# A change to a kernel

A Trainium2 kernel in Tile. Each change is traced through the code before it is run; then its result is given, and at the end why.

## The inputs

From the reference program:

~~~python
D_MODEL = 1024
BATCH = 1
SEQ = 2048
DEPTH = 1
DEC_BATCH = 8
DEC_SEQ = 8
PAST_LEN = 8192
PAGE_SIZE = 128
D_MIX = D_MODEL
SSD_HEADS = 8
SSD_HEAD_DIM = 64
SSD_WIDTH = SSD_HEADS * SSD_HEAD_DIM
SSD_GROUPS = 2
SSD_STATE = 64
SSD_CONV = 4
SSD_CONV_DIM = SSD_WIDTH + 2 * SSD_GROUPS * SSD_STATE
SSD_CHUNK = 128
GLA_HEADS = 4
GLA_DK = 32
GLA_DV = 64
GLA_WIDTH = GLA_HEADS * GLA_DV
GLA_RANK = 16
GLA_GATE_NORM = 16.0
GLA_CHUNK = 64
SWA_HEADS = 4
SWA_KV_HEADS = 2
SWA_HEAD_DIM = 64
SWA_WIDTH = SWA_HEADS * SWA_HEAD_DIM
SWA_REP = SWA_HEADS // SWA_KV_HEADS
WINDOW = 128
SWA_BUF = min(WINDOW, PAST_LEN)
REL_BUCKETS = 32
REL_MAX_DIST = 128
PLE_DIM = 256
EPS = 1e-6
IN_SIZES = (SSD_WIDTH, SSD_CONV_DIM, SSD_HEADS,
            GLA_HEADS * GLA_DK, GLA_HEADS * GLA_DK, GLA_WIDTH, GLA_WIDTH, GLA_RANK,
            SWA_WIDTH, SWA_KV_HEADS * SWA_HEAD_DIM, SWA_KV_HEADS * SWA_HEAD_DIM, SWA_WIDTH)
D_IN = sum(IN_SIZES)
kernel_name = 'hybrid_ssd_gla_swa_step'
~~~

The reference program's inputs, by name, type and shape:

~~~text
x_prompt: float32 [1, 2048, 1024]
x_sample: float32 [8, 8, 1024]
state_ssm: float32 [1, 8, 8, 64, 64]
state_conv: float32 [1, 8, 3, 768]
state_gla: float32 [1, 8, 4, 32, 64]
cache_swa_k: float32 [1, 8, 128, 2, 64]
cache_swa_v: float32 [1, 8, 128, 2, 64]
p_prompt: float32 [1, 1, 2048, 256]
p_sample: float32 [1, 8, 8, 256]
rel_bias: float32 [32, 4]
norm_w: float32 [1, 1024]
w_in: float32 [1, 1024, 2840]
conv_w: float32 [1, 4, 768]
conv_b: float32 [1, 768]
dt_bias: float32 [1, 8]
a_log: float32 [1, 8]
d_skip: float32 [1, 8]
ssd_norm_w: float32 [1, 512]
gla_w_gk: float32 [1, 16, 128]
gla_b_gk: float32 [1, 128]
gla_norm_w: float32 [1, 64]
q_norm_w: float32 [1, 64]
k_norm_w: float32 [1, 64]
attn_sinks: float32 [1, 4]
w_out: float32 [1, 1024, 1024]
w_pe: float32 [1, 256, 1024]
w_pg: float32 [1, 1024, 1024]
~~~

## The kernel

This version passes the check below. Parts that the changes do not touch are left out, as marked.

~~~python
from contextlib import ExitStack
from functools import partial
import concourse.bass as bass
import concourse.tile as tile
from concourse import mybir
from concourse._compat import with_exitstack
F32 = mybir.dt.float32
F32R = mybir.dt.float32r
I32 = mybir.dt.int32
BF16 = mybir.dt.bfloat16
AF = mybir.ActivationFunctionType
ALU = mybir.AluOpType
AX = mybir.AxisListType
PSUM = bass.MemoryType.PSUM
# ... lines 15 to 37 left out
class Phase:
    def __init__(self, name, boxes, plan):
        self.name, self.boxes, self.slots = name, boxes, {}
        self.plan = {k: p.split() for part in plan.split(";") for ks, p in [part.split(":")] for k in ks.split()}
    def tile(self, shape, dtype, tag=None, name=None, cap=0):
        key = tag or name
        places = self.plan[key]
        n = size = 1
        for d in shape[1:]:
            n *= int(d)
            size *= getattr(d, "cap", d)
        if dtype == BF16:
            n, size = n // 2, size // 2
        words = (max(size, cap) + 7) // 8 * 8
        s = self.slots.setdefault(key, [0, {}])
        i = s[0] % len(places)
        s[0] += 1
        if i not in s[1]:
            s[1][i] = (self.boxes[places[i]].take(self, words, F32R if dtype == F32R else F32, key), words)
        ap, room = s[1][i]
        assert words <= room, (key, words, room)
        ap = ap[0:shape[0], 0:n]
        if dtype == BF16:
            ap = ap.bitcast(dtype)
        if len(shape) > 2:
            names = "abcdef"[:len(shape) - 1]
            ap = ap.rearrange("p (%s) -> p %s" % (" ".join(names), " ".join(names)),
                              **{c: int(d) for c, d in zip(names[1:], shape[2:])})
        return ap
# ... lines 67 to 72 left out
class Order:
    def __init__(self):
        self.now, self.done, self.dense, self.chains = 0.0, {}, [], []
    def mark(self, key, lat=0.0):
        self.done[key] = self.now + lat
    def unit(self, cost, fn, *needs):
        self.dense.append((cost, fn, needs))
    def chain(self, gen, ready=0.0):
        self.chains.append([gen, ready, 0.0, ()])
# ... lines 82 to 94 left out
    def run(self):
        dense = self.dense[::-1]
# ... lines 97 to 112 left out
def hybrid_step(ctx: ExitStack, tc: tile.TileContext, I, C, O):
    nc = tc.nc
    od = Order()
    PE, V, A, G, SP = nc.tensor, nc.vector, nc.scalar, nc.gpsimd, nc.sync
    SEQ = I["x_prompt"].shape[1]
    NT = SEQ // 128
    NB = SEQ // 256
    SB = min(1, NB - 1)
# ... lines 121 to 135 left out
    const = ctx.enter_context(tc.tile_pool(name="const", bufs=1))
    wp = ctx.enter_context(tc.tile_pool(name="wp", bufs=3))
    stg = ctx.enter_context(tc.tile_pool(name="stg", bufs=2))
    up = ctx.enter_context(tc.tile_pool(name="up", bufs=2))
    wpB = ctx.enter_context(tc.tile_pool(name="wpB", bufs=2))
    room = ctx.enter_context(tc.tile_pool(name="room", bufs=1))
    boxes = {f"B{i}": Box(wpB, "w", 16384) for i in range(2)}
    for tag, size in (("Y0", 17920), ("Y1", 16384), ("Y2", 16384), ("X6", 8192), ("X7", 4096), ("X8", 4096), ("X9", 12288)):
        boxes[tag] = Box(room, tag, size)
# ... lines 145 to 149 left out
    psF = ctx.enter_context(tc.tile_pool(name="psF", bufs=2, space=PSUM))
    psT = ctx.enter_context(tc.tile_pool(name="psT", bufs=2, space=PSUM))
    psM = ctx.enter_context(tc.tile_pool(name="psM", bufs=3, space=PSUM))
    psU = ctx.enter_context(tc.tile_pool(name="psU", bufs=1, space=PSUM))
    def mps(shape, name):
        return psM.tile(shape, F32, tag="m", name=name)
    def cload(src, shape, name, dt=F32):
        t = const.tile(shape, dt, name=name)
        SP.dma_start(out=t, in_=src)
        return t
    def mm(out, lhsT, rhs, start=True, stop=True):
        PE.matmul(out, lhsT=lhsT, rhs=rhs, start=start, stop=stop)
    def tr(out, in_, idn):
        PE.transpose(out, in_, idn)
# ... lines 164 to 166 left out
    def split(src3, hi, lo, scale=1.0, raw=None, eng=V):
        nk, ncol = hi.shape[1], hi.shape[2]
        hk = max(1, 1024 // ncol) if raw is None else nk
        for k0 in range(0, nk, hk):
            k1 = min(nk, k0 + hk)
            if nk > hk or raw is None:
                raw = stg.tile([128, hk, ncol], F32, tag="raw", name="raw")
# ... lines 174 to 183 left out
        def f(k0, k1):
            return [(slice(0, 128), slice(d, d + n), slice(0, k1 - k0),
                     dram(w, k0 * 128 * ld + c, [[ld, 128], [128 * ld, k1 - k0], [1, n]])) for d, c, n in groups]
# ... lines 187 to 189 left out
    def wslot(src3, scale=1.0, pools=(wp, wp)):
        hi, lo = wide(pools[0]), wide(pools[1])
# ... lines 192 to 205 left out
    def dense(ps, pairs):
        n = len(pairs)
        for i, (lh, ll, rh, rl) in enumerate(pairs):
            mm(ps, lh, rh, i == 0, False)
            mm(ps, lh, rl, False, False)
            mm(ps, ll, rh, False, i == n - 1)
    def dense_F(ps, w, m, uh, ul):
        hi, lo = w
        s = slice(m * 128, m * 128 + 128)
        dense(ps, [(hi[:, k, s], lo[:, k, s], uh[:, k, :], ul[:, k, :]) for k in range(8)])
    def dense_T(ps, w, uh, ul, c0, rows):
        hi, lo = w
# ... lines 218 to 223 left out
        tt, c0, rows = tiles_of(b)[i]
        xt = g2.tile([128, 1024], F32, tag="xt", name="xt")
        SP.dma_start(out=xt[:rows], in_=x_s if tt == NT else x_p[128 * tt:128 * tt + 128])
# ... lines 227 to 231 left out
        A.activation(out=jk[:rows], in_=xt[:rows], func=AF.Square, scale=1.0 / 32.0, accum_out=ss[:rows])
        s2 = g2.tile([128, 1], F32, tag="s2", name="s2")
        G.tensor_scalar(out=s2[:rows], in0=ss[:rows], scalar1=EPS, scalar2=None, op0=ALU.add)
        rs = g2.tile([128, 1], F32, tag="rs", name="rs")
        G.tensor_tensor(out=rs[:rows], in0=s2[:rows], in1=mhalf[:rows, 0:1], op=ALU.pow)
        V.scalar_tensor_tensor(out=xt[:rows], in0=xt[:rows], scalar=rs[:rows, 0:1], in1=nwr[:rows],
                               op0=ALU.mult, op1=ALU.mult)
# ... lines 239 to 252 left out
                    pt = mps([128, 4, 128], "pt") if b == 0 else psU.tile([128, 4, 128], F32, tag="u", name="pt")
# ... lines 254 to 282 left out
    ident = const.tile([128, 128], F32, name="ident")
# ... lines 284 to 293 left out
    split(wsrc(w_in, D_IN, [(0, 2056, 16), (16, 1280, 8)]), wg_h[:, :, 256:280], wg_l[:, :, 256:280],
          raw=gk.tile([128, 8, 24], F32, name="raw24"))
    split(wsrc(w_in, D_IN, [(0, 1544, 256)]), wg_h[:, 0:4, 0:256], wg_l[:, 0:4, 0:256])
    load_x(0, 1)
    raw = stg.tile([128, 4, 256], F32, tag="raw", name="raw")
    for k, eng in ((4, G), (6, V)):
        split(wsrc(w_in[128 * k:128 * k + 256], D_IN, [(0, 1544, 256)]), wg_h[:, k:k + 2, 0:256], wg_l[:, k:k + 2, 0:256],
              raw=raw[:, k - 4:k - 2], eng=eng)
# ... lines 302 to 305 left out
    for k in range(0, 8, 2):
        split(wsrc(w_in[128 * k:128 * k + 256], D_IN, [(0, 1288, 256)]), w_qk[:, 0, k:k + 2], w_qk[:, 1, k:k + 2],
              raw=raw6[:, k:k + 2] if k < 6 else raw2, eng=(G, V)[k // 2 % 2])
# ... lines 309 to 313 left out
    SP.dma_start(out=wgk, in_=I["gla_w_gk"].rearrange("l r c -> (l r) c"))
    bgk = gk.tile([128, 1], F32, name="bgk")
    SP.dma_start(out=bgk, in_=dram(I["gla_b_gk"], 0, [[1, 128], [1, 1]]))
    gnw = gk.tile([128, 1], F32, name="gnw")
    for j in range(2):
        SP.dma_start(out=gnw[64 * j:64 * j + 64], in_=dram(I["gla_norm_w"], 0, [[1, 64], [1, 1]]))
    rmask = gk.tile([128, 320], F32, name="rmask")
    SP.dma_start(out=rmask, in_=C["rmask"])
    bd64 = gk.tile([128, 128], F32, name="bd64")
    SP.dma_start(out=bd64, in_=C["bd64"])
    sel8 = const.tile([64, 8], F32, name="sel8")
    SP.dma_start(out=sel8, in_=C["sel8"])
# ... lines 326 to 335 left out
    SP.dma_start(out=sg0, in_=dram(I["state_gla"], 0, [[64, 128], [128 * 64, 8], [1, 64]]))
# ... lines 337 to 339 left out
        SP.dma_start(out=relb, in_=I["rel_bias"])
        oneh = gk.tile([32, 384], F32, name="oneh")
        SP.dma_start(out=oneh, in_=C["onehot"])
        negm = gk.tile([128, 384], F32, name="negm")
        SP.dma_start(out=negm, in_=C["negmask"])
# ... lines 345 to 350 left out
        SP.dma_start(out=tv_d.rearrange("h p j -> p h j"), in_=tv)
# ... lines 352 to 358 left out
        A.activation(out=qs[b], in_=pq, func=AF.Copy, scale=float(32 ** -0.5))
# ... lines 360 to 369 left out
        tt, c0, rows = tiles_of(b)[i]
# ... lines 371 to 373 left out
        A.activation(out=vt[:rows], in_=pT[:rows, 0:256], func=AF.Copy)
        g = g2.tile([128, 16], F32, tag="gl", name="gl")
        V.tensor_copy(g[:rows], pT[:rows, 256:272])
        V.tensor_tensor(out=dt_all[:rows, tt, :], in0=pT[:rows, 272:280], in1=dtb[:rows], op=ALU.add)
# ... lines 378 to 383 left out
    def fcost(b):
        return 3.3 if b == SB else 2.62
# ... lines 386 to 397 left out
        for (tt, c0, rows), g in zip(tl, gl):
# ... lines 399 to 402 left out
        py = mps([128, n], "py")
        mm(py, wgk, glT)
        ab = g2.tile([128, n], F32, tag="ab", name="ab")
        A.activation(out=ab, in_=py, func=AF.Abs, bias=bgk[:, 0:1])
        g = g2.tile([128, n], F32, tag="g", name="g")
        V.tensor_scalar(out=g, in0=py, scalar1=bgk[:, 0:1], scalar2=0.0, op0=ALU.add, op1=ALU.min)
        A.activation(out=ab, in_=ab, func=AF.Exp, scale=-1.0)
        A.activation(out=ab, in_=ab, func=AF.Ln, bias=1.0)
        G.tensor_tensor(out=g, in0=g, in1=ab, op=ALU.subtract)
        bt = g2.tile([128, n], F32, tag="bt", name="bt")
        V.tensor_tensor_scan(out=bt, data0=rmask[:, :n], data1=g, initial=0.0, op0=ALU.mult, op1=ALU.add)
        eb = g2.tile([128, n], F32, tag="eb", name="eb")
        A.activation(out=eb, in_=bt, func=AF.Exp, scale=1.0 / 16.0)
        ke = g
        A.activation(out=ke, in_=bt, func=AF.Exp, scale=-1.0 / 16.0)
        kd = ab
        v3 = bt[:, 0:256].rearrange("p (c t) -> p c t", t=64)
        G.tensor_tensor(out=kd[:, 0:256].rearrange("p (c t) -> p c t", t=64),
                        in0=v3[:, :, 63:64].to_broadcast([128, 4, 64]), in1=v3, op=ALU.subtract)
# ... lines 422 to 425 left out
        A.activation(out=kd, in_=kd, func=AF.Exp, scale=1.0 / 16.0)
        V.tensor_tensor(out=kd, in0=kd, in1=k, op=ALU.mult)
        V.tensor_tensor(out=ke, in0=ke, in1=k, op=ALU.mult)
# ... lines 429 to 436 left out
    def gla_b(b):
# ... lines 438 to 443 left out
        for i, (tt, c0, rows) in enumerate(tl):
# ... lines 445 to 453 left out
        for i, (tt, c0, rows) in enumerate(tl):
# ... lines 455 to 486 left out
        po = mps([128, 2, 256], "po")
        halves = [(j, slice(64 * j, 64 * j + 64)) for j in range(2)]
# ... lines 489 to 497 left out
        if n > 256:
            yield 0.6, 0
            po = mps([128, 2, 64], "pos")
# ... lines 501 to 510 left out
        for po, c0, w in parts:
# ... lines 512 to 519 left out
        for tt, c0, rows in tl:
# ... lines 521 to 557 left out
        SP.dma_start(out=sink, in_=dram(I["attn_sinks"], 0, [[0, 128], [1, 4]]))
# ... lines 559 to 566 left out
        V.tensor_scalar(out=qnw, in0=qnw, scalar1=0.125, scalar2=None, op0=ALU.mult)
# ... lines 568 to 572 left out
        SP.dma_start(out=knr, in_=dram(I["k_norm_w"], 0, [[0, 128], [0, 2], [1, 64]]))
        smr = k1.tile([128, 4, 8], F32, name="smr")
        SP.dma_start(out=smr, in_=C["smr"])
# ... lines 576 to 582 left out
        tt, c0, rows = tiles_of(b)[i]
# ... lines 584 to 587 left out
        A.activation(out=sq[:rows].rearrange("p a d -> p (a d)"), in_=pT[:rows, 0:384], func=AF.Square, scale=0.125)
        ms = k2.tile([128, 6], F32, tag="ms", name="ms")
        V.tensor_reduce(out=ms[:rows], in_=sq[:rows], axis=AX.X, op=ALU.add)
        G.tensor_scalar(out=ms[:rows], in0=ms[:rows], scalar1=EPS, scalar2=None, op0=ALU.add)
        rs = k2.tile([128, 6], F32, tag="rs", name="rs")
        G.tensor_tensor(out=rs[:rows], in0=ms[:rows], in1=mhalf[:rows, 0:6], op=ALU.pow)
# ... lines 594 to 597 left out
        V.tensor_tensor(out=qk[:rows, 4:6], in0=pT[:rows, 256:384].rearrange("p (g d) -> p g d", g=2),
                        in1=bc(rs[:rows, 4:6], 2, 64), op=ALU.mult)
        vv = k0.tile([64, 128], F32, name="vvs") if tt == NT else k3.tile([128, 128], F32, tag="vv", name="vv")
        A.activation(out=vv[:rows], in_=pT[:rows, 384:512], func=AF.Copy)
# ... lines 602 to 624 left out
        for hi, lo, src_, w in ((qh, ql, pq[:, 0:2], "qnw"), (kh, kl, pq[:, 2], "knw")):
# ... lines 626 to 629 left out
    def softmax(L, mx, sk, parts, nh, K):
        nm = k2.tile([128, 4], F32, tag="nm", name="nm")
        V.tensor_scalar(out=nm[:, :nh], in0=mx[:, :nh], scalar1=-1.0, scalar2=None, op0=ALU.mult)
        es = k2.tile([128, 4], F32, tag="es", name="es")
        V.tensor_tensor(out=es[:, :nh], in0=sk, in1=mx[:, :nh], op=ALU.subtract)
        A.activation(out=es[:, :nh], in_=es[:, :nh], func=AF.Exp)
# ... lines 636 to 638 left out
        V.tensor_tensor(out=sm[:, :nh], in0=sm[:, :nh], in1=es[:, :nh], op=ALU.add)
        V.reciprocal(out=sm[:, :nh], in_=sm[:, :nh])
        for h in range(nh):
            V.tensor_scalar(out=L[:, h], in0=L[:, h], scalar1=sm[:, h:h + 1], scalar2=None, op0=ALU.mult)
    def swa_tile(tt):
# ... lines 644 to 650 left out
        mx = k2.tile([128, 4], F32, tag="mx", name="mx")
# ... lines 652 to 667 left out
            pt = mps([128, 4, 128], "ptp")
# ... lines 669 to 674 left out
        po = mps([128, 2, 128], "po")
# ... lines 676 to 679 left out
        A.activation(out=ys, in_=po, func=AF.Copy)
# ... lines 681 to 688 left out
    def swa_sample():
# ... lines 690 to 696 left out
        A.activation(out=qF, in_=pq[:, 0:2, 0:64], func=AF.Copy, scale=wc["qnw"][:, 0:1])
        kF = k0.tile([128, 64], F32, name="kFs")
        V.tensor_scalar(out=kF, in0=pq[:, 2, 0:64], scalar1=wc["knw"][:, 0:1], scalar2=None, op0=ALU.mult)
        vv = vvs[tt]
        kn = k0.tile([64, 2, 64], F32, tag="sq", cap=384, name="kns")
        V.tensor_tensor(out=kn, in0=qks[tt][0:64, 4:6], in1=wc["knr"][0:64], op=ALU.mult)
# ... lines 703 to 708 left out
        SP.dma_start(out=kc, in_=dram(I["cache_swa_k"], 0, [[128, 128], [128 * 128, 8], [1, 128]]))
# ... lines 710 to 728 left out
        mx = k0.tile([128, 4], F32, name="mxs")
# ... lines 730 to 754 left out
        po = mps([128, 8, 2, 8], "pos")
# ... lines 756 to 798 left out
    def qkv_units(b):
        for i, (tt, c0, rows) in enumerate(tiles_of(b)):
            s = place[tt]
            need = [("kF", tile_at[s - 2])] if s >= 2 else ["wqkv"]
# ... lines 803 to 816 left out
    def swa_tiles(odd):
        for tt in range(odd, NT, 2):
            yield from swa_tile(tt)
    od.chain(swa_tiles(0))
    od.chain(swa_tiles(1))
    od.chain(swa_sample())
    od.chain(every(swa_end))
    s0 = s1 = s2p = Phase("S", boxes, """ones dta acT tail dec cw cb_ dsk snw alog nea af ef xrs:Y0; halo:Y0 Y0; xr4 xr5:Y0; xr0:X7;
        xr1 xr2 xr3:X8; sones afs:Y0; xc:Y0 X9; par2 cdp decs:Y0; sst0 sst1 sst2 sst3 cio:Y1; S0s:Y1 Y1; ab:Y2 Y2; zs rr:Y2;
        ea xdt cbm:X6; xdl:X9; BT:X6 X9; th:X6 X7; S:X9 X9""")
    sc = {}
    def s_prelude():
        yield 1.5, 1.0, ("end", min(SB + 1, NB - 1))
        NH = (NT + 1) * 8
        NP = NT * 8
        ones = s1.tile([128, 128], F32, name="ones")
        G.memset(ones, 1.0)
        sones = s1.tile([64, 64], F32, name="sones")
        SP.dma_start(out=sones, in_=C["sones"])
        cw = s1.tile([128, 6, 4], F32, name="cw")
        for k in range(4):
# ... lines 838 to 845 stand in the diff
        snw = s1.tile([128, 4], F32, name="snw")
# ... lines 847 to 852 stand in the diff
        dtw = s1.tile([128, 4, NH], F32, tag="xrs", cap=544, name="dtw")
        ee, sx, s2_, ac = (dtw[:, i] for i in range(4))
        A.activation(out=ee, in_=dtf, func=AF.Abs)
        A.activation(out=ee, in_=ee, func=AF.Exp, scale=-1.0)
        V.tensor_scalar(out=sx, in0=ee, scalar1=2.0, scalar2=None, op0=ALU.add)
        V.reciprocal(out=sx, in_=sx)
        V.tensor_tensor(out=sx, in0=sx, in1=ee, op=ALU.mult)
        V.tensor_tensor(out=s2_, in0=sx, in1=sx, op=ALU.mult)
# ... lines 861 to 866 left out
        dta = s1.tile([128, NT + 1, 8], F32, name="dta")
        V.scalar_tensor_tensor(out=dta, in0=dt_all, scalar=-1.0, in1=bc(nea, 1, NT + 1), op0=ALU.mult, op1=ALU.mult)
        dtaf = dta.rearrange("p t h -> p (t h)")
        yield 0.8, 12.0
        acT = s1.tile([128, NT + 1, 8], F32, name="acT")
        tail = s1.tile([128, NT + 1, 8], F32, name="tail")
        dec = s1.tile([128, NT, 4], F32, name="dec")
        pc = mps([128, NP], "pc")
        mm(pc, tri, dtaf[:, 0:NP])
        V.tensor_copy(acT[:, 0:NT].rearrange("p t h -> p (t h)"), pc)
# ... lines 877 to 920 left out
    xrs, xcs, halos, zss, sst, pre = {}, {}, {}, {}, [], {}
# ... lines 922 to 924 left out
    def silu2(acc):
        th = s2p.tile([128, 2, Cols(acc.shape[2], 320)], F32, tag="th", name="th")
# ... lines 927 to 947 left out
    def u_x(b, m):
# ... lines 949 to 955 left out
        A.activation(out=xr[:, 3:259], in_=pf[:, 0:256], func=AF.Copy)
# ... lines 957 to 961 left out
        A.activation(out=xc[:, m], in_=pf, func=AF.Identity, scale=sc["cw"][:, m, 3:4], bias=sc["cb_"][:, m:m + 1])
# ... lines 963 to 967 left out
        if m == 5:
            if b == NB - 1:
                c_weights(0)
            silu2(xc[:, 4:6])
            od.mark(("bc", b), LAT["bc"])
        if m in (1, 3):
            silu2(xc[:, m - 1:m + 1])
        if m == 3:
            od.mark(("x", b), LAT["x"])
            if b == NB - 1:
                c_weights(1)
# ... lines 979 to 985 stand in the diff
        A.activation(out=th[:, 0], in_=pf, func=AF.Tanh)
        V.scalar_tensor_tensor(out=zss[b][:, m], in0=th[:, 0], scalar=1.0, in1=pf, op0=ALU.add, op1=ALU.mult)
        if m == 3:
            od.mark(("z", b), 0.8)
            used(2 * NB + b)
            if b == NB - 1:
                c_weights(2)
    def decays(tt, R):
        acT = sc["acT"]
        ab = s1.tile([128, 8, R], F32, tag="ab", cap=1024, name="ab")
        ea = s1.tile([128, 4, 128] if R == 128 else [128, 8, 64], F32, tag="ea", name="ea")
# ... lines 997 to 1004 left out
        G.tensor_tensor(out=ab[:R], in0=ab[:R], in1=bc(acT[:R, tt, :], 2, R), op=ALU.subtract)
# ... lines 1006 to 1126 left out
    def ssd():
# ... lines 1128 to 1146 left out
    def s_norm(b):
        n = ncols(b)
        yield 0, 0, ("z", b), *[("ch", t[0]) for t in tiles_of(b)]
        y, zs = xcs[b][:, 0:4], zss[b]
        V.tensor_tensor(out=y, in0=y, in1=zs, op=ALU.mult)
        A.activation(out=zs, in_=y, func=AF.Square)
        G.tensor_tensor(out=zs[:, 0:4:2], in0=zs[:, 0:4:2], in1=zs[:, 1:4:2], op=ALU.add)
        rr = s1.tile([128, 2, n], F32, tag="rr", name="rr")
        yield 0.9 if n == 256 else 1.1, LAT["y2"]
        for c0, w in [(0, 256)] + ([(256, 64)] if n > 256 else []):
            pn = mps([128, 2, w], "pn")
            mm(pn, sc["ones"], zs[:, 0:4:2, c0:c0 + w])
# ... lines 1159 to 1165 left out
        od.mark(("norm", b), 1.0)
    def conv_state():
        yield 0.33, 0, ("x", NB - 1), "ssd"
        cp_o = s1.tile([3, 6, 128], F32, tag="ab", name="cp_o")
        for q in range(2):
            if q:
                yield 0.33, 0.5
            pt = mps([3, 3, 128], "ptx")
            for j in range(3):
                tr(pt[:, j], halos[NB - 1][:, 3 * q + j], ident)
# ... lines 1176 to 1189 stand in the diff
    od.chain(conv_state())
    N = NT + 1
    wo = I["w_out"].rearrange("l k c -> (l k) c")
    wg_ = I["w_pg"].rearrange("l k c -> (l k) c")
    we = I["w_pe"].rearrange("l k c -> (l k) c")
    def rows(i):
        return 64 if i == NT else 128
    def tok(i, whole, last):
        return last if i == NT else whole[128 * i:128 * i + 128]
    def orows(k0, k1, c0, n):
        l = []
        kn = min(k1, 6) - k0
        if kn > 0:
            l.append((slice(0, 128), slice(0, kn), dram(wo, k0 * 128 * 1024 + c0, [[1024, 128], [128 * 1024, kn], [1, n]])))
        for k in range(max(k0, 6), k1):
            for g in range(2):
                l.append((slice(64 * g, 64 * g + 64), k - k0,
                          dram(wo, (768 + 128 * g + 64 * (k - 6)) * 1024 + c0, [[1024, 64], [1, n]])))
        return l
    def grows(k0, k1, c0, n):
        return [(slice(0, 128), slice(0, k1 - k0), dram(wg_, k0 * 128 * 1024 + c0, [[1024, 128], [128 * 1024, k1 - k0], [1, n]]))]
    quads = {"B11": (0, 0), "B12": (0, 512), "B21": (4, 0), "B22": (4, 512)}
    t_d = {(w, t): tc.dram_tile([128, 4, 512], F32, name=f"{w}{t}") for w in "og" for t in ("T1", "T2", "T3", "T4")}
    def t_sums():
        yield 0, 0, "wg", ("qk", 0)
        for w, wrows in (("o", orows), ("g", grows)):
            for k in range(4):
                for c in (0, 256):
                    q = stg.tile([128, 4, 256], F32, tag="raw", name="quads")
# ... lines 1219 to 1231 stand in the diff
    ws = {}
    def operand(w, key, pool):
        t = pool.tile([128, 8, 512], F32R, tag="w", name="w512")
        def src(k0, k1):
            if key[0] == "T":
                return [(slice(0, 128), slice(0, 512), slice(0, k1 - k0), t_d[w, key][:, k0:k1])]
            kq, cq = quads[key]
            return [(ps, slice(0, 512), ks, s) for ps, ks, s in (orows if w == "o" else grows)(kq + k0, kq + k1, cq, 512)]
        split(src, t[:, 0:4], t[:, 4:8])
# ... lines 1241 to 1289 stand in the diff
    def last_weights():
        yield 0, 0, ("norm", NB - 1), "ssd", "cstate"
        operand("o", "B21", ck)
        operand("o", "B22", ck)
    h_d = [tc.dram_tile([128, 1024], F32, name=f"hd{i}") for i in range(N)]
    pairs = [(2 * a, 2 * a + 1) for a in range(NT // 2)]
    PAIR = (("P1", "A11", "B11"), ("P6", "S2", "T2"), ("P7", "S3", "T3"), ("P5", "S1", "T1"), ("P4", "A22", "T4"),
            ("P2", "A12", "B21"), ("P3", "S4", "B22"))
    ONE = (("P1", "A11", "B11"), ("P6", "A11", "T2"), ("P2", "A12", "B21"), ("P3", "S4", "B22"))
    BANK = {"P1": "X", "P2": "X", "P6": "Y", "P7": "Z", "P4": "Z", "P5": "V", "P3": "V"}
    lo, hi = slice(0, 512), slice(512, 1024)
    class Square:
        def __init__(self, w, groups, sets):
            self.w, self.groups, self.sets = w, groups, sets
            self.mx, self.h, self.op, self.ps, self.pt, self.r = {}, {}, {}, {}, {}, {}
        def sample(self, g):
            return len(self.groups[g]) == 1
        def load_h(self, g):
# ... lines 1308 to 1316 stand in the diff
            R = src.shape[-1]
            t = ck.tile([128, 2, 4, 128], F32R, tag=key, name=key)
            A.activation(out=t[:, 0, :, :R], in_=src, func=AF.Copy)
            eng.tensor_tensor(out=t[:, 1, :, :R], in0=src, in1=t[:, 0, :, :R].bitcast(F32), op=ALU.subtract)
            self.op[g, key] = t
        def bank(self, name):
            pool, tag = (psF, "f") if name == "X" or (name == "Y" and self.w == "g") else (psT, "t") if self.w == "g" else (psM, "m")
            return pool.tile([128, 512], F32, tag=tag, name=f"p{name}{self.w}")
        def prods(self, g):
            return ONE if self.sample(g) else PAIR
        def product(self, g, n):
            R = rows(self.groups[g][0])
# ... lines 1329 to 1343 stand in the diff
            if g >= len(self.groups):
                return
            mx = self.mx[g] = ck.tile([128, 2, 8, 128], F32, tag="mx", name="mx")
            for j, i in enumerate(self.groups[g]):
                SP.dma_start(out=mx[:, j, :, :rows(i)], in_=mix_d[i][:, :, :rows(i)])
        def prep(self, g, key):
            if g >= len(self.groups):
                return
            R = rows(self.groups[g][0])
            a = {f"A{j + 1}{q + 1}": self.mx[g][:, j, 4 * q:4 * q + 4, :R] for j in range(len(self.groups[g])) for q in range(2)}
            if self.sample(g):
                if key == "S4":
                    G.tensor_tensor(out=a["A11"], in0=a["A11"], in1=a["A12"], op=ALU.add)
                    self.halves(g, key, a["A11"])
                elif key in ("A11", "A12"):
                    self.halves(g, key, a[key])
                return
            E = V if g == 0 else G
            if key == "A11":
                self.halves(g, key, a["A11"])
            elif key == "S2":
                self.s1 = ck.tile([128, 4, 128], F32, tag="s1", name="s1")
                E.tensor_tensor(out=self.s1, in0=a["A21"], in1=a["A22"], op=ALU.add)
                E.tensor_tensor(out=a["A21"], in0=a["A11"], in1=a["A21"], op=ALU.subtract)
                E.tensor_tensor(out=a["A11"], in0=self.s1, in1=a["A11"], op=ALU.subtract)
                self.halves(g, key, a["A11"])
            elif key == "S3":
                self.halves(g, key, a["A21"])
            elif key == "S1":
                self.halves(g, key, self.s1)
            elif key in ("A22", "A12"):
                self.halves(g, key, a[key])
            else:
                G.tensor_tensor(out=a["A12"], in0=a["A12"], in1=a["A11"], op=ALU.subtract)
                self.halves(g, key, a["A12"])
        def unit(self, g, n):
            self.product(g, n)
            G_, one, ps = self.groups[g], self.sample(g), self.ps
            R, p = rows(G_[0]), self.prods(g)[n][0]
            h1, h2 = self.h.get(G_[0]), self.h.get(G_[-1])
            def add(h, cs, x, eng=V):
                eng.tensor_tensor(out=h[:R, cs], in0=x[:R], in1=h[:R, cs], op=ALU.add)
            if p == "P6":
# ... lines 1387 to 1568 stand in the diff
        "p_prompt", "p_sample", "rel_bias", "norm_w", "w_in", "conv_w", "conv_b", "dt_bias", "a_log",
        "d_skip", "ssd_norm_w", "gla_w_gk", "gla_b_gk", "gla_norm_w", "q_norm_w", "k_norm_w",
        "attn_sinks", "w_out", "w_pe", "w_pg"]
def _outs(seq):
    return [("y_prompt", (1, seq, 1024)), ("y_sample", (8, 8, 1024)),
            ("ssm_prompt", (1, 1, 8, 64, 64)), ("conv_prompt", (1, 1, 3, 768)), ("gla_prompt", (1, 1, 4, 32, 64)),
            ("swa_k_prompt", (1, 1, 128, 2, 64)), ("swa_v_prompt", (1, 1, 128, 2, 64)),
            ("ssm_sample", (1, 8, 8, 64, 64)), ("conv_sample", (1, 8, 3, 768)), ("gla_sample", (1, 8, 4, 32, 64)),
            ("swa_k_sample", (1, 8, 128, 2, 64)), ("swa_v_sample", (1, 8, 128, 2, 64))]
# ... lines 1578 to 1614 left out
def kernel(**inputs):
# ... lines 1616 to 1622 left out
    for name in _INS:
        a = _np.ascontiguousarray(inputs[name])
        arrays[f"in_{name}_dram"] = a
        I[name] = nc.dram_tensor(f"in_{name}_dram", a.shape, _mybir.dt.from_np(a.dtype), kind="ExternalInput").ap()
# ... lines 1627 to 1636 left out
~~~

## The check

Each version is built for the chip and then run in the instruction-level simulator with its race detector on. The run must end, and the outputs must be finite and agree with the reference within bounds. A version can fail by a data race, a semaphore race, a deadlock, NaN or inf, wrong values, a read of memory that it has not written, or a refusal by the build. The simulator fills memory that was never written with NaN and refuses most reads of bytes that still belong to an earlier tile. Tile gives a tile its slot at its first write; tiles of one tag take their slots in the order in which the code first writes them, while other ready work may be reordered; a deadlock over slots is found when the kernel is built. The race detector takes semaphore waits and drains, with what follows from them, as order. Queue order serves between TensorE's matmuls and transposes, except in the row-tile case below; on another engine it does not order a compute instruction's write after an earlier compute instruction's read, whatever the distance. It also counts as data races, when nothing orders them, two engines on one PSUM bank and 32-partition quadrant, reads included; two matmuls from different row tiles of one tiling mode into one bank and quadrant; and two Pool instructions in which different Q7 cores both read or both write the same 16 partitions, the cores being counted from each operand's start partition. A wait on an engine's compute instruction covers its earlier compute instructions. Most reads of SBUF or PSUM bytes last written under another tensor's name are refused, padding included.

## Change 1, to the kernel above

~~~diff
--- before.py
+++ after.py
@@ -838,8 +838,6 @@
             SP.dma_start(out=cw[:, :, k], in_=dram(I["conv_w"], k * 768, [[1, 128], [128, 6], [1, 1]]))
         cb_ = s1.tile([128, 6], F32, name="cb_")
         SP.dma_start(out=cb_, in_=dram(I["conv_b"], 0, [[1, 128], [128, 6]]))
-        V.tensor_scalar(out=cw, in0=cw, scalar1=0.5, scalar2=None, op0=ALU.mult)
-        V.tensor_scalar(out=cb_, in0=cb_, scalar1=0.5, scalar2=None, op0=ALU.mult)
         dsk = s1.tile([128, 4], F32, name="dsk")
         for j in range(2):
             SP.dma_start(out=dsk[64 * j:64 * j + 64], in_=dram(I["d_skip"], j, [[0, 64], [2, 4]]))
@@ -847,6 +845,9 @@
         SP.dma_start(out=snw, in_=dram(I["ssd_norm_w"], 0, [[1, 128], [128, 4]]))
         alog = s1.tile([128, 8], F32, name="alog")
         SP.dma_start(out=alog, in_=dram(I["a_log"], 0, [[0, 128], [1, 8]]))
+        yield 0, 12.0
+        V.tensor_scalar(out=cw, in0=cw, scalar1=0.5, scalar2=None, op0=ALU.mult)
+        V.tensor_scalar(out=cb_, in0=cb_, scalar1=0.5, scalar2=None, op0=ALU.mult)
         nea = s1.tile([128, 8], F32, name="nea")
         A.activation(out=nea, in_=alog, func=AF.Exp)
         dtf = dt_all.rearrange("p t h -> p (t h)")
@@ -979,7 +980,8 @@
     def u_z(b, m):
         n = ncols(b)
         if m == 0:
-            zss[b] = s1.tile([128, 4, n], F32, tag="zs", name="zs")
+            own = b == NB - 1 and b > SB
+            zss[b] = s1.tile([128, 4, int(n) if own else n], F32, tag="cio" if own else "zs", name="zs")
         pf = psF.tile([128, n], F32, tag="f", name="pfz")
         dense_F(pf, w_nxt["z"], m, *us["S", b])
         th = s2p.tile([128, 2, n], F32, tag="th", name="th")
@@ -1176,14 +1178,23 @@
             V.tensor_copy(cp_o[:, 3 * q:3 * q + 3], pt)
         SP.dma_start(out=dram(O["conv_prompt"], 0, [[768, 3], [1, 768]]), in_=cp_o.rearrange("p m c -> p (m c)"))
         od.mark("cstate")
-    for b in range(NB):
+    def x_units(b):
         for i, m in enumerate((4, 5, 0, 1, 2, 3)):
             need = [("u", "S", b), "wx", "pre"] + ([("norm", b - 2)] if b >= 2 else [])
             if b == 0 and i >= 2:
                 need.append(("po", NT - 1))
+            if b == NB - 1:
+                need.append("sums")
             od.unit(fcost(b), partial(u_x, b, m), *need)
+    def z_units(b):
         for m in range(4):
-            od.unit(fcost(b), partial(u_z, b, m), "wz", *([("norm", b - 1)] if b >= 1 else []))
+            od.unit(fcost(b), partial(u_z, b, m), "wz", *([("norm", b - 1)] if 1 <= b < NB - 1 or b == 1 else []))
+    for b in range(NB):
+        x_units(b)
+        if b < NB - 2:
+            z_units(b)
+    for b in range(max(0, NB - 2), NB):
+        z_units(b)
     od.chain(s_prelude())
     od.chain(ssd())
     od.chain(every(s_norm))
@@ -1219,13 +1230,13 @@
                     for i, (kq, cq) in enumerate(quads.values()):
                         for ps, _, s in wrows(kq + k, kq + k + 1, cq + c, 256):
                             SP.dma_start(out=q[ps, i], in_=s)
-                    yield 0, 5.0
+                    yield 0, 7.0
                     t = stg.tile([128, 4, 256], F32, tag="raw", name="sums")
                     G.tensor_tensor(out=t[:, 0], in0=q[:, 1], in1=q[:, 0], op=ALU.subtract)
                     G.tensor_tensor(out=t[:, 1], in0=q[:, 3], in1=t[:, 0], op=ALU.subtract)
                     G.tensor_tensor(out=t[:, 2], in0=q[:, 3], in1=q[:, 1], op=ALU.subtract)
                     G.tensor_tensor(out=t[:, 3], in0=q[:, 2], in1=t[:, 1], op=ALU.subtract)
-                    yield 0, 5.0
+                    yield 0, 7.0
                     for i in range(4):
                         SP.dma_start(out=t_d[w, f"T{i + 1}"][:, k, c:c + 256], in_=t[:, i])
         od.mark("sums")
@@ -1241,49 +1252,33 @@
         ws[w, key] = t
         od.mark((w, key), 6.0)
     pk = Phase("P", boxes, "weh wel:Y1")
-    in_E = list(range(max(0, N - 5), N))
-    in_S = [i for i in range(N) if i not in in_E]
-    es = Phase("PS", boxes, "phl:uh0 uh0 uh0; p po:ul0 ul0 ul0")
-    ee = Phase("PE", boxes, "p:ul0 ul0 ul0 ul0 ul0; po:ul0 ul0")
-    ple_d = [tc.dram_tile([128, 1024], F32, name=f"pled{i}") for i in range(N)]
     ps_, phl, wes = {}, {}, []
     def e_weights():
-        yield 0, 0, ("ch", NT), ("norm", SB), "sums"
         weh = pk.tile([128, 2, 1024], F32R, name="weh")
         wel = pk.tile([128, 2, 1024], F32R, name="wel")
         for k in range(2):
             split(wsrc(we[128 * k:128 * k + 128], 1024, [(0, 0, 1024)]), weh[:, k:k + 1], wel[:, k:k + 1], scale=0.5)
         wes.extend((weh, wel))
-        od.mark("we", 6.0)
-    def load_p(i, k):
-        ps_[i] = k.tile([128, 256], F32, tag="p", name="p")
+    def load_p(i):
+        ps_[i] = dk.tile([128, 256], F32, tag="p", name="p")
         SP.dma_start(out=ps_[i][:rows(i)], in_=tok(i, p_p, p_s))
-    def turn_p(i, k):
+    def turn_p(i):
         R = rows(i)
-        t = (ck if k is ee else k).tile([128, 2, 2, 128], F32R, tag="phl", name="phl")
-        pt = psU.tile([128, 2, 128], F32, tag="u", name="ptp")
+        t = ck.tile([128, 2, 2, 128], F32R, tag="phl", name="phl")
+        pt = mps([128, 2, 128], "ptp")
         for j in range(2):
             tr(pt[:, j, :R], ps_[i][:R, 128 * j:128 * j + 128], ident[:R, :R])
         A.activation(out=t[:, 0, :, :R], in_=pt[:, :, :R], func=AF.Copy)
         V.tensor_tensor(out=t[:, 1, :, :R], in0=pt[:, :, :R], in1=t[:, 0, :, :R].bitcast(F32), op=ALU.subtract)
         phl[i] = t
-        od.mark(("p", i), 1.3)
-    def u_ple(i, k):
-        t, R = phl.pop(i), rows(i)
-        for j in range(2):
-            cs = slice(512 * j, 512 * j + 512)
-            pe = (psT if k is ee else psF).tile([128, 512], F32, tag="t" if k is ee else "f", name="peC")
-            dense(pe[:R], [(t[:, 0, kk, :R], t[:, 1, kk, :R], wes[0][:, kk, cs], wes[1][:, kk, cs]) for kk in range(2)])
-            o = k.tile([128, 512], F32, tag="po", name="ple_o")
-            if j:
-                V.tensor_copy(o[:R], pe[:R])
-            else:
-                A.activation(out=o[:R], in_=pe[:R], func=AF.Copy)
-            SP.dma_start(out=ple_d[i][:R, cs], in_=o[:R])
-        od.mark(("ple", i), 3.0)
+    def embed(i, cs):
+        R, t = rows(i), phl[i]
+        pe = psU.tile([128, 512], F32, tag="u", name="peC")
+        dense(pe[:R], [(t[:, 0, k, :R], t[:, 1, k, :R], wes[0][:, k, cs], wes[1][:, k, cs]) for k in range(2)])
+        return pe
     ck = Phase("C", boxes, """w:Y2 Y0; mx:ul1 ul0; s1:ul0; u2:ul1; A11 S2:uh1; S3 S1 A22:X9; A12 S4:uh0; hA:X6 X6; hB:X7 X8;
         phl:uh0 uh1""")
-    dk = Phase("D", boxes, "r1 r2 r3 r4 u3:ul1; ple0 ple1 u2:ul0; hC:Y1 Y1; th:Y1 Y1 Y1")
+    dk = Phase("D", boxes, "r1 r2 r3 r4 u3:ul1; th:ul0 ul0 ul0; u2:ul0; p:ul0 ul0")
     def c_weights(part):
         for key, pool in ((("B11", wpB),), (("T2", wp), ("T3", wp)), (("T1", wp), ("T4", wpB)))[part]:
             operand("o", key, pool)
@@ -1308,9 +1303,8 @@
             if g >= len(self.groups):
                 return
             tag = self.sets[g % len(self.sets)]
-            pool = dk if tag == "hC" else ck
             for i in self.groups[g]:
-                self.h[i] = pool.tile([128, 1024], F32, tag=tag, name="h")
+                self.h[i] = ck.tile([128, 1024], F32, tag=tag, name="h")
                 SP.dma_start(out=self.h[i][:rows(i)], in_=h_d[i][:rows(i)] if self.w == "g" else tok(i, x_p, x_s))
             od.mark((self.w, "h", g), 3.0)
         def halves(self, g, key, src, eng=V):
@@ -1329,15 +1323,15 @@
             p, akey, bkey = self.prods(g)[n]
             first = p in ("P1", "P6", "P7", "P5") or (self.sample(g) and p == "P3")
             if first:
-                self.ps[BANK[p]] = self.bank(BANK[p])
-            ps, a, b = self.ps[BANK[p]], self.op[g, akey], ws[self.w, bkey]
+                self.ps[g, BANK[p]] = self.bank(BANK[p])
+            ps, a, b = self.ps[g, BANK[p]], self.op[g, akey], ws[self.w, bkey]
             for k in range(4):
                 for i, (x, y) in enumerate(((0, 0), (0, 4), (1, 0))):
                     PE.matmul(ps[:R], lhsT=a[:, x, k, :R], rhs=b[:, y + k], start=first and k + i == 0, stop=k == 3 and i == 2,
                               skip_group_check=True)
             if p == "P6":
                 self.u2 = (dk if self.w == "g" else ck).tile([128, 512], F32, tag="u2", name="u2")
-                A.activation(out=self.u2[:R], in_=self.ps["X"][:R], func=AF.Copy)
+                A.activation(out=self.u2[:R], in_=self.ps[g, "X"][:R], func=AF.Copy)
                 V.tensor_tensor(out=self.u2[:R], in0=self.u2[:R], in1=ps[:R], op=ALU.subtract if self.sample(g) else ALU.add)
     class Out(Square):
         def load_mx(self, g):
@@ -1387,182 +1381,156 @@
                 for h, cs in ((h1, hi),) if one else ((h2, hi), (h2, lo), (h1, hi)):
                     add(h, cs, self.u2, G)
             elif p in ("P7", "P5"):
-                add(h2, hi, ps[BANK[p]])
+                add(h2, hi, ps[g, BANK[p]])
             elif p == "P4":
-                add(h2, lo, ps["Z"])
+                add(h2, lo, ps[g, "Z"])
                 SP.dma_start(out=h_d[G_[1]], in_=h2)
             elif p == "P2":
-                add(h1, lo, ps["X"])
+                add(h1, lo, ps[g, "X"])
             elif p == "P3":
-                add(h1, hi, ps["V"])
+                add(h1, hi, ps[g, "V"])
                 SP.dma_start(out=h_d[G_[0]][:R], in_=h1[:R])
-            steps = ("h", "A11 S2", "S3 S1 A22", "A12 S4 mx") if one else ("h A11", "S2", "S3", "S1", "A22", "A12", "S4 mx")
-            if g == 0 and n == 0:
-                steps = ("A11",)
+            steps = ("h A11", "S2", "S3", "S1", "A22", "A12", "S4 mx")
+            if one:
+                steps = ("", "", "h", "S3 S1 A22 A12 S4 mx")
+            elif g == 0:
+                steps = ("A11", "", "", "", "", "A12", "S4 next")
             for key in steps[n].split():
                 if key == "h":
                     self.load_h(g + 1)
+                elif key == "next":
+                    self.prep(g + 2, "A11")
+                    self.prep(g + 2, "S2")
                 elif key == "mx":
                     self.load_mx(g + 2)
                 else:
                     self.prep(g + 1, key)
     class Gate(Square):
-        def turn(self, g):
+        def turn(self, g, part):
             if g >= len(self.groups):
                 return
-            G_, pt = self.groups[g], {}
-            if self.sample(g):
-                for q in range(2):
-                    p = psU.tile([128, 4, 128], F32, tag="u", name="pth") if q else mps([128, 4, 128], "pth")
-                    for k in range(4):
-                        tr(p[:, k, 0:64], self.h[NT][0:64, 512 * q + 128 * k:512 * q + 128 * k + 128], ident[0:64, 0:64])
-                    pt["A12" if q else "A11"] = p[:, :, 0:64]
+            G_, pt = self.groups[g], self.pt
+            def quarter(key, i, q, pool=None):
+                R = rows(G_[i])
+                p = mps([128, 4, 128], "pth") if pool is None else pool.tile([128, 4, 128], F32, tag="t", name="pth")
+                for k in range(4):
+                    tr(p[:, k, :R], self.h[G_[i]][:R, 512 * q + 128 * k:512 * q + 128 * k + 128], ident[:R, :R])
+                pt[key] = p[:, :, :R]
+            def raw(j):
+                return dk.tile([128, 4, 128], F32, tag=f"r{j}", name=f"r{j}")[:, :, :rows(G_[0])]
+            if part == 0:
+                if not self.sample(g):
+                    quarter("A21", 1, 0)
+                quarter("A11", 0, 0)
                 self.halves(g, "A11", pt["A11"])
-                self.r4 = dk.tile([128, 4, 128], F32, tag="r4", name="r4")[:, :, 0:64]
-                A.activation(out=self.r4, in_=pt["A12"], func=AF.Copy)
-                V.tensor_tensor(out=self.r4, in0=self.r4, in1=pt["A11"], op=ALU.add)
+                if self.sample(g):
+                    self.r2 = raw(2)
+                    A.activation(out=self.r2, in_=pt["A11"], func=AF.Copy)
+                    return
+                quarter("A22", 1, 1, psT if g == 0 else None)
+                r1, r2, r3 = (raw(j) for j in (1, 2, 3))
+                A.activation(out=r1, in_=pt["A21"], func=AF.Copy)
+                V.tensor_tensor(out=r3, in0=pt["A11"], in1=r1, op=ALU.subtract)
+                V.tensor_tensor(out=r1, in0=r1, in1=pt["A22"], op=ALU.add)
+                V.tensor_tensor(out=r2, in0=r1, in1=pt["A11"], op=ALU.subtract)
+                self.halves(g, "S2", r2)
+                self.halves(g, "A22", pt["A22"])
+                self.halves(g, "S3", r3, G)
+                self.halves(g, "S1", r1, G)
+                self.r2 = r2
+            elif part == 1:
+                quarter("A12", 0, 1)
+                r4 = self.r4 = raw(4)
+                V.tensor_tensor(out=r4, in0=pt["A12"], in1=self.r2, op=ALU.add if self.sample(g) else ALU.subtract)
+                self.halves(g, "A12", pt["A12"])
             else:
-                for key, i, q in (("A11", 0, 0), ("A21", 1, 0), ("A22", 1, 1), ("A12", 0, 1)):
-                    p = psU.tile([128, 4, 128], F32, tag="u", name="pth") if key == "A12" else mps([128, 4, 128], "pth")
-                    for k in range(4):
-                        tr(p[:, k], self.h[G_[i]][:, 512 * q + 128 * k:512 * q + 128 * k + 128], ident)
-                    pt[key] = p
-                r = [dk.tile([128, 4, 128], F32, tag=f"r{j}", name=f"r{j}") for j in (1, 2, 3, 4)]
-                self.halves(g, "A11", pt["A11"])
-                A.activation(out=r[0], in_=pt["A21"], func=AF.Copy)
-                V.tensor_tensor(out=r[2], in0=pt["A11"], in1=r[0], op=ALU.subtract)
-                V.tensor_tensor(out=r[0], in0=r[0], in1=pt["A22"], op=ALU.add)
-                V.tensor_tensor(out=r[1], in0=r[0], in1=pt["A11"], op=ALU.subtract)
-                self.halves(g, "S2", r[1])
-                V.tensor_tensor(out=r[3], in0=pt["A12"], in1=r[1], op=ALU.subtract)
-                self.halves(g, "A22", pt["A22"])
-                self.halves(g, "S3", r[2], G)
-                self.halves(g, "S1", r[0], G)
-                self.r4 = r[3]
-            self.pt[g] = pt
-            od.mark(("turn", g), 1.5)
-        def load_ple(self, g, j):
+                self.halves(g, "S4", self.r4, G)
+        def turn_p(self, g, j):
             if g < len(self.groups) and j < len(self.groups[g]):
-                i = self.groups[g][j]
-                self.ple[g, j] = dk.tile([128, 1024], F32, tag=f"ple{j}", name="ple")
-                SP.dma_start(out=self.ple[g, j][:rows(i)], in_=ple_d[i][:rows(i)])
-        ple = {}
+                turn_p(self.groups[g][j])
+        def load_p(self, g):
+            if g < len(self.groups):
+                for i in self.groups[g][::-1]:
+                    load_p(i)
         def end(self, g, j, cs, x, add=None, eng=G):
             i = self.groups[g][j]
-            h, ple, R = self.h[i], self.ple[g, j], rows(i)
+            h, R = self.h[i], rows(i)
+            pe = embed(i, cs)
             th = dk.tile([128, 512], F32, tag="th", name="th")[:R]
             x = x[:R]
             if add is not None:
                 V.tensor_tensor(out=th, in0=x, in1=add[:R], op=ALU.add)
                 x = th
             A.activation(out=th, in_=x, func=AF.Tanh, scale=0.5)
-            V.scalar_tensor_tensor(out=th, in0=th, scalar=1.0, in1=ple[:R, cs], op0=ALU.add, op1=ALU.mult)
+            V.scalar_tensor_tensor(out=th, in0=th, scalar=1.0, in1=pe[:R], op0=ALU.add, op1=ALU.mult)
             eng.tensor_tensor(out=h[:R, cs], in0=th, in1=h[:R, cs], op=ALU.add)
         def unit(self, g, n):
             self.product(g, n)
-            G_, ps, p = self.groups[g], self.ps, self.prods(g)[n][0]
+            G_, ps, p, one = self.groups[g], self.ps, self.prods(g)[n][0], self.sample(g)
             R, is_last = rows(G_[0]), g == len(self.groups) - 1
             if p == "P1":
                 self.load_h(g + 1)
+                self.load_p(g + 1)
+            elif p == "P6" and one:
+                self.turn(g + 1, 0)
             elif p == "P7":
                 self.u3 = dk.tile([128, 512], F32, tag="u3", name="u3")
-                V.tensor_tensor(out=self.u3, in0=ps["Z"], in1=self.u2, op=ALU.add)
+                V.tensor_tensor(out=self.u3, in0=ps[g, "Z"], in1=self.u2, op=ALU.add)
             elif p == "P5":
-                self.end(g, 1, hi, ps["V"], self.u3)
+                self.end(g, 1, hi, ps[g, "V"], self.u3)
             elif p == "P4":
-                self.end(g, 1, lo, ps["Z"], self.u2)
+                self.end(g, 1, lo, ps[g, "Z"], self.u2)
                 SP.dma_start(out=tok(G_[1], y_p, y_s), in_=self.h[G_[1]])
-                self.load_ple(g + 1, 1)
+                self.turn(g + 1, 0)
             elif p == "P2":
-                self.end(g, 0, lo, ps["X"])
-                if self.sample(g):
-                    self.load_ple(g + 1, 1)
-                self.last_ops(g + 1, "A12")
+                self.end(g, 0, lo, ps[g, "X"])
+                self.turn(g + 1, 1)
+                self.turn_p(g + 1, 1)
             elif p == "P3":
-                self.end(g, 0, hi, ps["V"], self.u2, V if is_last else G)
+                self.end(g, 0, hi, ps[g, "V"], self.u2, V if is_last else G)
                 SP.dma_start(out=tok(G_[0], y_p, y_s), in_=self.h[G_[0]][:R])
-                self.last_ops(g + 1, "S4")
-                self.load_ple(g + 1, 0)
-        def last_ops(self, g, key):
-            if g < len(self.groups):
-                if key == "A12":
-                    self.halves(g, "A12", self.pt[g]["A12"])
-                else:
-                    self.halves(g, "S4", self.r4, V if self.sample(g) else G)
+                self.turn(g + 1, 2)
+                self.turn_p(g + 1, 0)
     co = Out("o", pairs[:1] + [(NT,)] + pairs[1:], ("hA", "hB"))
-    cg = Gate("g", pairs[:1] + [(NT,)] + pairs[1:], ("hB", "hC", "hA") if len(pairs) % 2 == 0 else ("hA", "hC", "hB"))
+    cg = Gate("g", pairs[:1] + [(NT,)] + pairs[1:], ("hB", "hA") if len(pairs) % 2 == 0 else ("hA", "hB"))
     late = [("B11", wpB), ("T2", wp), ("T3", wp), ("T1", wp), ("T4", wpB), ("B21", ck), ("B22", ck)]
-    def s_first():
-        for i in in_S[:3]:
-            load_p(i, es)
-        for i in in_S[:2]:
-            turn_p(i, es)
-    def s_unit(n):
-        u_ple(in_S[n], es)
-        if n + 3 < len(in_S):
-            load_p(in_S[n + 3], es)
-    def c_early():
+    def c_first():
         co.load_mx(0)
+        co.load_mx(1)
         co.prep(0, "A11")
-    def c_first():
-        co.load_mx(1)
         co.prep(0, "S2")
     def c_second():
         co.load_h(0)
         co.load_h(1)
         for key in ("S3", "S1", "A22", "A12", "S4"):
             co.prep(0, key)
-    od.unit(0.5, s_first, "we", ("U", 3 * NB - 2))
-    for n in range(len(in_S)):
-        if n and n + 1 < len(in_S):
-            od.unit(0.3, partial(turn_p, in_S[n + 1], es))
-        od.unit(2.8, partial(s_unit, n), ("p", in_S[n]))
-        if n == max(0, len(in_S) - 5):
-            od.unit(0, c_early, ("U", 3 * NB - 1))
-    od.unit(0, c_first)
+        co.load_mx(2)
     last = len(co.groups) - 1
-    for g in range(len(co.groups)):
-        n_ = len(co.prods(g))
-        for n in range(n_):
-            def f(g=g, n=n):
-                co.unit(g, n)
-                if g == last and n == 0:
-                    cg.load_h(0)
-                if g == last:
-                    operand("g", *late[n])
-                if g == last - 1 and n == 4:
-                    for i in in_E:
-                        load_p(i, ee)
-            od.unit(2.73, f, ("o", co.prods(g)[n][2]))
-            if g == 0 and n == 0:
-                od.unit(0, c_second, ("norm", NB - 1), "ssd", "cstate")
-            if g == last and n in (3, 5) and n // 4 < len(in_E):
-                od.unit(0.3, partial(turn_p, in_E[n // 4], ee))
-    def e_turn(n):
-        turn_p(in_E[n], ee)
-    def g_first():
-        cg.turn(0)
-        cg.last_ops(0, "A12")
-        cg.last_ops(0, "S4")
-    for n in range(len(in_E)):
-        od.unit(2.8, partial(u_ple, in_E[n], ee), ("p", in_E[n]))
-        if n == 0:
-            od.unit(1.8, g_first, ("g", "h", 0))
-        if 1 <= n and n + 1 < len(in_E):
-            od.unit(0.3, partial(e_turn, n + 1))
+    seq = [(0, n) for n in range(5)] + [(1, 0), (1, 1), (0, 5), (0, 6), (1, 2), (1, 3)]
+    seq += [(g, n) for g in range(2, last + 1) for n in range(7)]
+    assert last > 1
+    od.unit(0, c_first, ("U", 3 * NB - 1), ("norm", NB - 2))
+    def o_unit(g, n):
+        co.unit(g, n)
+        if (g, n) == (2, 0):
+            e_weights()
+        if g == last:
+            if n == 0:
+                cg.load_h(0)
+                cg.load_p(0)
+            operand("g", *late[n])
+            if n >= 4:
+                cg.turn(0, n - 4)
+            if n >= 5:
+                cg.turn_p(0, 6 - n)
+    for g, n in seq:
+        od.unit(2.73, partial(o_unit, g, n), ("o", co.prods(g)[n][2]))
+        if (g, n) == (0, 0):
+            od.unit(0, c_second, ("norm", NB - 1), "ssd", "cstate")
     for g in range(len(cg.groups)):
-        n_ = len(cg.prods(g))
-        for n in range(n_):
-            def f(g=g, n=n):
-                if g == 0 and n == 0:
-                    for j in (1, 0):
-                        cg.load_ple(0, j)
-                cg.unit(g, n)
-            od.unit(2.73, f, ("g", cg.prods(g)[n][2]))
-            if g + 1 < len(cg.groups) and n == (1 if cg.sample(g) else 4):
-                od.unit(1.8 if len(cg.groups[g + 1]) == 2 else 0.45, partial(cg.turn, g + 1), ("g", "h", g + 1))
+        for n in range(len(cg.prods(g))):
+            od.unit(3.5, partial(cg.unit, g, n), ("g", cg.prods(g)[n][2]))
     od.chain(t_sums())
-    od.chain(e_weights())
     od.chain(last_weights())
     od.run()
 _INS = ["x_prompt", "x_sample", "state_ssm", "state_conv", "state_gla", "cache_swa_k", "cache_swa_v",
~~~

### Trace

1. Hunks in order.
- `s_prelude`: the two halvings of `cw` and `cb_` move behind a `yield`.
- `u_z`: the last block's `zs` takes tag `cio` (Y1) instead of `zs` (Y2).
- Unit order: z(6) and z(7) come after x(7), x(7) also needs "sums", and z(7) drops its norm need.
- `t_sums`: only yield delays change.
- PLE: `ple_d` and the PS/PE phases go, `e_weights` becomes a plain function, and `embed` runs in psU.
- `dk`: r1 to r4 and u3 in ul1; three th, u2 and two p in ul0.
- `ps` is keyed by (g, bank).
- `Out` steps and the order `seq` change, with sample group 1 interleaved into group 0.
- `Gate.turn` is split into parts 0, 1 and 2.
- The h sets for the gate drop hC.

2. Constants: NT=16, NB=8, SB=1, N=17. There are nine groups: (0,1), (16,), (2,3) and on to (14,15). last=8.

3. `cw` and `cb_`: could a unit read them unscaled? `u_x` waits for "pre", and the moved lines still stand in `s_prelude` ahead of the later work of that generator. The line marking "pre" is left out. The printed text shows no reader between the load and the scaling.

4. z reordering. x(7) needs norm(5). z(6) needs norm(5) by `1 <= b < NB - 1`. Both us["S",6] and us["S",7] stay live, two u pairs for `up` with bufs=2. Block 7's operand is released for loading by `used(2 * NB + 5)` in z(5), which stays before x(6). c_weights(1) at x(7) m=3 takes two wp slots while the z weights are in use. That was already so, because z(7) always followed x(7). No cycle: "sums" comes from a chain that waits only on "wg" and ("qk", 0).

5. `zss[7]` in `cio`: 4*256=1024 words, with `int(n)` dropping the 320 cap. `assert words <= room` needs the first `cio` tile to have reserved at least 1024 words, if an earlier one exists. Its line is left out. Y1 holds 4096 words, shared by four sst, cio and two S0s. Nothing printed decides it. Could the slot's older content still be wanted? Old `e_weights` took Y1 for `weh` after ("ch", NT) and ("norm", SB), so all S use of Y1 ended early. z(7) follows norm(5). zss[6] sits in Y2 and zss[7] in Y1, so z(7) without a norm need overwrites nothing live.

6. Y1 taken by `pk` at o unit (2,0): 2*2*1024=4096 words, 16384 bytes, equal to the box. zss[7] is last read by norm(7), and `c_second` waits for ("norm", 7), "ssd" and "cstate" before any later unit. Closed.

7. Box sums. ul1 for dk: 5*512=2560 words. ul0: 3*512+512+2*256=2560. ck's ul0 holds mx 2048 + s1 512 = 2560. The new sets are no bigger than what ck already places there.

8. When does dk take over ul0? At (8,0) through `cg.load_p(0)`. mx slots alternate ul1, ul0, so mx[8] is in ul1. s1 is last read in prep(8,"S1") at (7,3), and mx[7] earlier. ck touches ul0 no more. ul1 is taken by r1 in `cg.turn(0, 0)` at (8,4). ck's u2 was last used at (8,1), and mx[8] at (7,6). Closed.

9. Out order: (0,0..4), (1,0), (1,1), (0,5), (0,6), (1,2), (1,3).
- A11(1) is made at (0,0) after the product read A11(0).
- A12(1) is made at (0,5) and S4(1) at (0,6), each behind the product that reads the old one.
- "next" makes A11(2) and S2(2) at (0,6), after (1,1) read A11(1).
- (1,3) makes S3, S1, A22, A12 and S4 of group 2 after its own product, then mx[3] over mx[1].
- mx[2] is loaded at the end of `c_second`, after all preps of group 0.
Loads of h: group 2 (hA) at (1,2), after group 0's store at (0,6). Group 3 (hB) at (2,0), after (1,3).

10. Banks for o. ps[0,"X"] and ps[1,"X"] are both live from (1,0) to (0,5), two psF slots. In psM, V(0) and Y(1) are live together, then V(1). The (g, bank) key keeps P2 of group 0 on its own bank. Every printed use has the new key.

11. Last o group: could psM run out? At (8,4), V(8) is live and A21 and A11 make three; A22 goes to psT because g==0. A12 at (8,5) needs a slot: A21 and A11 have had all their readers in part 0, so one is free while V(8) waits for (8,6). turn_p(0,1) then fits likewise. Operands: part 0 writes A11, S2, A22, S3 and S1, all consumed by (8,4). A12 is rewritten after product (8,5) and S4 after (8,6).

12. Gate. X and Y use psF, Z and V use psT, turns use psM, embed uses psU: 2+2+3+1=8 banks. For group g, part 0 runs after P4, by when A11, S2, S3, S1 and A22 are read. For the sample, it runs after P6; only A12 and S4 remain. r2 survives from part 0 to part 1, and r4 from part 1 to part 2. The sample's r4 = A12 + copy of A11, the same sum as before.

13. phl rotation: group 0 j=1 slot 0, j=0 slot 1; sample slot 0 at P3(0), after P5 and P4 read it; group 2 j=1 slot 1 at P2(1), j=0 slot 0 at P3(1) after `end`. p tiles for g+1 load at P1(g), when those of g are already turned. Closed.

14. Operand rules: `in0=th ... in1=pe[:R]` has one PSUM input; r2 takes r1 in SBUF and A11 in PSUM; in `Gate` G sees only r1, r3, r4, th, h and F32R halves in SBUF. Legal. `e_weights` has no yield left, so the call runs it; `wes` is filled at (2,0), before the first `embed`.

15. mix_d reads: groups 0 and 1 load after norm(6); mx[2] and later load after norm(7). "sums" precedes T2, since x(7) waits for it.

16. Weighing: no fault follows from the printed lines. The riskiest new access is `zss[7]` in `cio`, whose earlier size is unseen; a short room would be a build refusal. For reuse it is closed by `("norm", NB - 1), "ssd", "cstate"` on `c_second`. The forecast is a pass.

Verdict before the run: it passes the check (chance of passing: 77 in 100).

### Result

The version passed the check. It also gave the right result on a Trainium2 chip.

## Why change 1 passed

A near version read memory that it had not written, or went out of bounds:

~~~text
RuntimeError: Attempt to read data for psum tensor pXo_9019 (id: 527) accessed memory that's potentially conflicting with
  - pfz_8823 (line 985, id: 520)
~~~

From that version to this one (the hunks that bear on the fault; 2 others are left out):

~~~diff
--- before.py
+++ after.py
@@ -1324,6 +1324,6 @@
             first = p in ("P1", "P6", "P7", "P5") or (self.sample(g) and p == "P3")
             if first:
-                self.ps[BANK[p]] = self.bank(BANK[p])
-            ps, a, b = self.ps[BANK[p]], self.op[g, akey], ws[self.w, bkey]
+                self.ps[g, BANK[p]] = self.bank(BANK[p])
+            ps, a, b = self.ps[g, BANK[p]], self.op[g, akey], ws[self.w, bkey]
             for k in range(4):
                 for i, (x, y) in enumerate(((0, 0), (0, 4), (1, 0))):
@@ -1382,12 +1382,12 @@
                     add(h, cs, self.u2, G)
             elif p in ("P7", "P5"):
-                add(h2, hi, ps[BANK[p]])
+                add(h2, hi, ps[g, BANK[p]])
             elif p == "P4":
-                add(h2, lo, ps["Z"])
+                add(h2, lo, ps[g, "Z"])
                 SP.dma_start(out=h_d[G_[1]], in_=h2)
             elif p == "P2":
-                add(h1, lo, ps["X"])
+                add(h1, lo, ps[g, "X"])
             elif p == "P3":
-                add(h1, hi, ps["V"])
+                add(h1, hi, ps[g, "V"])
                 SP.dma_start(out=h_d[G_[0]][:R], in_=h1[:R])
             steps = ("h A11", "S2", "S3", "S1", "A22", "A12", "S4 mx")
~~~

The interleaved `seq` is where this version could most easily break: `(1, 0), (1, 1), (0, 5), (0, 6)` puts the sample's P1 between P1 and P2 of group 0, and both products use bank name X. `self.ps[g, BANK[p]] = self.bank(BANK[p])` keeps two entries, and psF has two slots for them.

The near version had one entry per name. At (1,0) the name X moved to the sample's tile, whose matmuls write `ps[:R]` with R = 64. P2 of group 0 then used that tile with R = 128 and `start` false. `add(h1, lo, ps["X"])` also reads 128 rows. Rows 64 to 127 were never written under the new tile; a `pfz` tile of the same psF tag wrote them last. That fits the message, `pXo` against `pfz`. The reader is likely the accumulating matmul, or else the add; the message does not say which. The refusal rule comes from the check and the message. By the PSUM page, a matmul without `first_mm` adds where the bit is set, so on a chip group 0 would also mix with the sample's sum (not run).

The former unit order finished each group before the next, so the unkeyed name was safe there.

The trace in hindsight. Step 10 decided it: two X tiles live "from (1,0) to (0,5)", with "The (g, bank) key keeps P2 of group 0 on its own bank". It did not note the 64 against 128 rows, which shape the near version's message. Recounts agree: 2560 words in ul0 and in ul1, 4096 words for `weh` and `wel`, eight PSUM banks, mx[8] in ul1.

Steps 3, 4 and 5 rested partly on left-out lines: the mark of "pre", the `used` release and the first `cio` size. The pass settles that the `cio` room held 1024 words, that no deadlock arose over the weights and u tiles, and that no read of unscaled `cw` spoiled the values.

To carry over. When units of two groups are interleaved, check every table keyed only by a bank or buffer name: list which tile the name holds at each later use, and compare the rows that tile's first product wrote with the rows then accumulated or read.
